# A change to a kernel

A Trainium2 kernel in raw Bass. Each change is traced through the code before it is run; then its result is given, and at the end why.

## The inputs

From the reference program:

~~~python
D_MODEL = 1024
BATCH = 1
SEQ = 256
DEPTH = 2
CHUNK = 64
Q_BLOCK = 128
ROPE_THETA = 10000.0
EPS = 1e-6
HG_HEADS = 4
HG_DIM = 128
HG_WIDTH = HG_HEADS * HG_DIM
AT_HEADS = 8
AT_KV_HEADS = 2
AT_DIM = 64
AT_WIDTH = AT_HEADS * AT_DIM
KV_WIDTH = AT_KV_HEADS * AT_DIM
IDX_HEADS = 4
IDX_DIM = 64
TOPK_MAX = 256
EVEN_IN = 4 * HG_WIDTH + AT_WIDTH + 2 * KV_WIDTH + IDX_HEADS * IDX_DIM + IDX_DIM + IDX_HEADS
MIX_WIDTH = HG_WIDTH + AT_WIDTH
SSM_INNER = 2 * D_MODEL
SSM_HEAD_DIM = 64
SSM_HEADS = SSM_INNER // SSM_HEAD_DIM
SSM_GROUPS = 4
SSM_STATE = 128
SSM_CONV = 4
SSM_CONV_CH = SSM_INNER + 2 * SSM_GROUPS * SSM_STATE
ODD_IN = SSM_INNER + SSM_CONV_CH + SSM_HEADS
MOE_GROUPS = 4
MOE_PER_GROUP = 8
MOE_EXPERTS = MOE_GROUPS * MOE_PER_GROUP
MOE_TOPK = 2
MOE_FF = 512
N_EVEN = (DEPTH + 1) // 2
N_ODD = DEPTH // 2
kernel_name = "hybrid_hgrn2_dsa_mamba2_hmoe"
~~~

The reference program's inputs, by name, type and shape:

~~~text
x: float32 [1, 256, 1024]
mix_norm: float32 [2, 1024]
ffn_norm: float32 [2, 1024]
ev_w_in: float32 [1, 1024, 3140]
hg_lb_logits: float32 [2, 512]
hg_out_norm: float32 [1, 512]
at_q_norm: float32 [1, 64]
at_k_norm: float32 [1, 64]
ev_w_out: float32 [1, 1024, 1024]
od_w_in: float32 [1, 1024, 5152]
od_conv_w: float32 [1, 4, 3072]
od_conv_b: float32 [1, 3072]
od_dt_bias: float32 [1, 32]
od_A_log: float32 [1, 32]
od_D: float32 [1, 32]
od_out_norm: float32 [1, 2048]
od_w_out: float32 [1, 2048, 1024]
moe_wg: float32 [2, 1024, 4]
moe_bg: float32 [2, 4]
moe_we: float32 [2, 1024, 32]
moe_be: float32 [2, 32]
moe_w1: float32 [2, 32, 1024, 512]
moe_w3: float32 [2, 32, 1024, 512]
moe_w2: float32 [2, 32, 512, 1024]
~~~

## The kernel

This version passes the check below. Parts that the changes do not touch are left out, as marked.

~~~python
import numpy as np
D, S, P = 1024, 256, 128
KT = D // P
NT = S // P
RING, EXTRA = 7, 3
SWDGE_BYTES = 512
UNIT = 4096
EPS = 1e-6
NEG = -1.0e30
GONE = -3.0e38
MARK = 3.0e38
HG = 4
TOPK = 64
EXPERTS, GROUP, CAP, FF = 32, 4, 32, 512
NGROUPS = EXPERTS // GROUP
ROUNDS = S // CAP
MIX_UNITS = (9, 15)
STEP_UNITS = 3 * GROUP
SSM_H, SSM_G = 32, 4
PAIRS, NL = 16, 4
ORDER = [(e, part) for e in range(GROUP) for part in range(3)]
# ... lines 22 to 31 left out
S_VEC, S_FG, S_WR, S_BR, S_QK, S_DT, S_DSK, S_END = 0, 180, 196, 772, 844, 972, 980, 1012
# ... lines 33 to 62 left out
def build(nc, A, out):
    import concourse.bass as bass
# ... lines 65 to 67 left out
    ALU, ACT, AX = mybir.AluOpType, mybir.ActivationFunctionType, mybir.AxisListType
    ctx = ExitStack()
    with ctx:
        def sb(name, shape, dt=f32, c=ctx):
            return c.enter_context(nc.sbuf_tensor(name, shape, dt))
        def sem(name):
            return ctx.enter_context(nc.semaphore(name))
        class Chain:
            def __init__(self, eng, s, base=0):
                self.eng, self.s, self.base, self.n = eng, s, base, 0
            def put(self, ins):
                self.n += 1
                ins.then_inc(self.s, 1)
            def wait(self):
                self.eng.wait_ge(self.s, self.base + self.n)
            def link(self, ins):
                self.put(ins)
                self.wait()
# ... lines 86 to 88 left out
        ones = sb("ones", [P, 256])
# ... lines 90 to 97 left out
        ident = con[:, C_ID:C_ID + P]
        mask3 = con[:, C_M3:C_M3 + 384]
        strict = con[:, C_STRICT:C_STRICT + P]
        adm = con[:, C_ADM:C_ADM + 512].rearrange("p (a s) -> p a s", a=2)
        cs = con[:, C_CS:C_CS + 128].rearrange("p (a s) -> p a s", a=2)
        iota = con[:, C_IOTA:C_IOTA + 32]
# ... lines 104 to 106 left out
        fg = small[:, S_FG:S_FG + 16].rearrange("p (l k) -> p l k", l=2)
# ... lines 108 to 112 left out
        bank = [ctx.enter_context(nc.psum_tensor(f"bank{i}", [P, 512], f32)) for i in range(8)]
# ... lines 114 to 151 left out
            cT = sb("cT", [P, SSM_G, S], c=c)
            cbm = sb("cbm", [P, SSM_G, 3 * P], c=c)
            bs = sb("bs", [P, 2, S], c=c)
            rsb = sb("rsb", [P, S], c=c)
            dg = sb("dg", [P, NT, P], c=c)
            dnat = sb("dnat", [P, NT, 2, 32], c=c)
            dch_ = sb("dch_", [P, 16], c=c)
            cumT = sb("cumT", [P, S], c=c)
            dtT = sb("dtT", [P, S], c=c)
            sq_row = sb("sq_row", [P, 3, S], c=c)
            part32 = sb("part32", [P, 1], c=c)
        dtmp = xd[:, 0, :].rearrange("p (n t) -> p n t", n=8)
        lw = xn[:, :, :].rearrange("p a d -> p (a d)")[:, 0:384 * NL].rearrange("p (n t) -> p n t", n=NL)
        def yT(g, k):
# ... lines 166 to 172 stand in the diff
            gtab = sb("gtab", [P, ROUNDS * NGROUPS, 8], c=c)
            extra2 = sb("extra2", [P, UNIT], c=c)
            extra0 = sb("extra0", [P, UNIT], c=c)
            sel = sb("sel", [P, 8, CAP], c=c)
            sg = sb("sg", [P, 2, P], c=c)
            he = sb("he", [P, 2, P], c=c)
            heT = sb("heT", [P, 2, P], c=c)
            lg = sb("lg", [P, NT, 36], c=c)
            gp = sb("gp", [P, NT, 16], c=c)
            gr = sb("gr", [P, NT, 16], c=c)
            ep = sb("ep", [P, NT, 40], c=c)
# ... lines 184 to 190 stand in the diff
        in_con, in_lvl, in_sm = sem("in_con"), sem("in_lvl"), sem("in_sm")
        in_xT, in_x = sem("in_xT"), sem("in_x")
        full = [[sem(f"full{l}_{s}") for s in range(RING + EXTRA)] for l in range(2)]
        mixed = [sem("mixed0")]
        used = [sem(f"used{l}") for l in range(2)]
        rw_ok, xn_ok, hT_ps, hT_v, hT_a = (sem(n) for n in ("rw_ok", "xn_ok", "hT_ps", "hT_v", "hT_a"))
        sq_ok, rms_ok = sem("sq_ok"), sem("rms_ok")
        zero_ok = sem("zero_ok")
        x_new, wr_ok = sem("x_new"), sem("wr_ok")
        dch, ach = sem("dch"), sem("ach")
        e_out, e_dve, e_half, half_ps, sg_ok = sem("e_out"), sem("e_dve"), sem("e_half"), sem("half_ps"), sem("sg_ok")
        rs_ps = sem("rs_ps")
        rot_ok, rot_ps, rot_t = sem("rot_ok"), sem("rot_ps"), sem("rot_t")
        ix_ps, ix_rel, ix_ok, lb_in, lb_ex = sem("ix_ps"), sem("ix_rel"), sem("ix_ok"), sem("lb_in"), sem("lb_ex")
# ... lines 205 to 218 left out
        rt_ps, rt_in, rt_ex, rt_sel, rk_ps, rt_ok, lg_ok, ga_ok, tab_ok, acc = (sem(n) for n in
            ("rt_ps", "rt_in", "rt_ex", "rt_sel", "rk_ps", "rt_ok", "lg_ok", "ga_ok", "tab_ok", "acc"))
        names = ("s_ok", "pg_ok", "ga_ps", "xt_ok", "pt_ps", "pt_ok", "si_ok", "he_ok", "ht_ps", "ht_ok", "dh_ps", "yv_ok", "ya_ok", "scat")
# ... lines 222 to 250 left out
        def _(sp):
# ... lines 252 to 255 left out
            def moe_unit(layer, x_, part, e):
                sp.dma_start(moe_memory(layer, x_, part), moew[layer, bass.ds(e, 1), part, :, :].rearrange("e p c -> (e p) c")) \
# ... lines 258 to 265 left out
            for layer in range(2):
# ... lines 267 to 283 left out
                for step, (e, part) in NEXT:
                    if (e, part) in SECOND:
                        sp.wait_ge(used[layer], step * STEP_UNITS + finished(*SHARED[e, part]))
                    else:
                        sp.wait_ge(used[layer], finished(*SHARED.get((e, part), (e, part))))
                    moe_unit(layer, e, part, step * GROUP + e)
                sp.wait_ge(rt_ok, layer + 1)
                last_step = sp.value_load(rounds[0:1, 2 + layer:3 + layer], min_val=NGROUPS - 1, max_val=ROUNDS * NGROUPS - 1)
                with sp.Fori(1, last_step) as i:
                    for e, part in ORDER:
# ... lines 294 to 297 left out
                        moe_unit(layer, e, part, ((i + 1) % NGROUPS) * GROUP + e)
# ... lines 299 to 304 left out
        def _(pe):
            mm, tr = nc.tensor.matmul, nc.tensor.transpose
            def turnover(b, n):
                for _ in range(n):
                    mm(bank[b][:, :], zero_b[:, 0:P], zero_b, start=True, stop=True)
            def loaded(layer, unit):
                pe.wait_ge(full[layer][slot_of(layer, unit)], full_at(layer, unit))
            def raw_transposes(n):
                for t in range(NT):
                    pe.wait_ge(x_new, HT_NEW[n] + 2 * t + 2)
                    for k in range(KT):
                        last = tr(bank[HT_BANK[n] + 2 * t + k // 4][:, P * (k % 4):P * (k % 4) + P], x[:, t, P * k:P * k + P], ident)
                        if k % 4 == 3:
                            last.then_inc(hT_ps, 1)
            def rows_half(unit, t, b):
                n = EVEN[unit][1]
                w = wslot(0, unit, n)
                for k in range(KT):
                    last = mm(bank[b][:, 0:n], hT[:, k, P * t:P * t + P], w[:, k, :], start=(k == 0), stop=(k == KT - 1))
                return last
            def cols_half(unit, c2, b):
                w = wslot(0, unit, 512)
                for c in (2 * c2, 2 * c2 + 1):
                    for k in range(KT):
                        last = mm(bank[b][:, 256 * (c % 2):256 * (c % 2) + 256], w[:, k, P * c:P * c + P],
                                  hT[:, k, :], start=(k == 0), stop=(k == KT - 1))
                return last
            def head_transposes(pairs):
                for s_ in pairs:
                    for t in range(NT):
                        last = tr(bank[4 + s_ // 2][:, 256 * (s_ % 2) + P * t:256 * (s_ % 2) + P * t + P],
                                  rb[:, t, 2 * s_:2 * s_ + 2, :].rearrange("p h d -> p (h d)"), ident)
                    if s_ % 2 or s_ == 4:
# ... lines 338 to 350 left out
            for t in range(NT):
                last = mm(bank[5][:, P * t:P * t + P], ones[:, 0:P], dg0[:, t, :], start=True, stop=True)
# ... lines 353 to 364 left out
            for t in range(NT):
                n = P * (t + 1)
                for h in range(4):
                    r0 = 64 * (h % 2)
                    last = mm(bank[4 + 2 * t + h % 2][:, n * (h // 2):n * (h // 2) + n], tt_[r0:r0 + 64, 5 + h // 2, P * t:P * t + P],
# ... lines 370 to 393 left out
            def score(b):
# ... lines 395 to 399 left out
                for m, h in enumerate(heads):
                    r0, o = 64 * (h // 4), m % (len(heads) // 2)
                    last = mm(bank[4 + h // 4][:, n * o:n * o + n], tt_[r0:r0 + 64, h % 4, P * t:P * t + P],
                              tt_[r0:r0 + 64, 4, 0:n], start=True, stop=True)
                last.then_inc(ql_ps, 1)
            def turn(b):
                pe.wait_ge(at_exp, b + 1)
                for j in range(8):
                    last = tr(bank[6 + j // 4][:, P * (j % 4):P * (j % 4) + P], pr[:, P * j:P * j + P], ident)
                    if j % 4 == 3:
                        last.then_inc(at_tps, 1)
            def value(b):
                t, heads = BATCHES[b]
                pe.wait_ge(at_t, 2 * (b + 1))
                for m, h in enumerate(heads):
                    for s_ in range(t + 1):
                        j = m * (t + 1) + s_
                        last = mm(bank[4][:, 64 * m:64 * m + 64], pT[:, P * j:P * j + P], av[:, s_, 64 * (h // 4):64 * (h // 4) + 64],
                                  start=(s_ == 0), stop=(s_ == t))
                last.then_inc(pv_ps, 1)
            def level(v):
# ... lines 421 to 426 left out
                for t in range(NT if v < 8 else 1):
                    for h in range(HG):
                        o = bank[t][:, P * h:P * h + P]
                        if v == 0:
                            last = mm(o, kk[:, h, P * t:P * t + P], qT[:, h, P * t:P * t + P], start=True, stop=True)
                        else:
                            e, tq = xe[:, v % 2, h, :], t if v < 8 else 1
                            last = mm(o, e[:, P * t:P * t + P], e[:, P * tq:P * tq + P], start=True, stop=True)
                last.then_inc(lv_ps, 1)
            def hgrn_sum(_):
                pe.wait_ge(e_half, 4)
                pe.wait_ge(lv_ok, 9)
                for t in range(NT):
                    for h in range(HG):
                        for s_ in range(t + 1):
                            w = aX[:, h, :] if s_ < t else aT[:, t, h, :]
                            last = mm(bank[2 + t][:, P * h:P * h + P], w, vv[:, s_, P * h:P * h + P], start=(s_ == 0), stop=(s_ == t))
# ... lines 444 to 446 left out
            def out_transposes(u, src):
                for b in (2 * u, 2 * u + 1):
                    for i in range(2):
                        for t in range(NT):
                            k = 2 * (b % 2) + i
                            last = tr(bank[4 + b][:, 256 * i + P * t:256 * i + P * t + P], src[:, t, P * k:P * k + P], ident)
                    last.then_inc(mo_ps[0], 1)
            def out_product(u):
# ... lines 455 to 457 left out
                for t in range(NT):
                    for k in range(4):
                        for h in range(2):
                            last = mm(bank[2 * t + h][:, :], hT[:, 4 * OUT_BLOCKS[0][u] + k, P * t:P * t + P], w[:, k, 512 * h:512 * h + 512],
# ... lines 462 to 473 left out
            def moe(layer, n):
                m = M[layer]
                raw_transposes(n)
                pe.wait_ge(wr_ok, 1)
                for t in range(NT):
                    for k in range(KT):
                        if k % 4 == 0:
                            pe.wait_ge((hT_v, hT_a)[k // 4], 2 + 2 * n + t + 1)
                        last = mm(bank[4 * layer][:, 36 * t:36 * t + 36], hT[:, k, P * t:P * t + P], wr[:, layer, k, :], start=(k == 0), stop=(k == KT - 1))
                last.then_inc(rt_ps, 1)
                for a in (1, 2, 3, 0):
                    if a == 0:
                        pe.wait_ge(lg_ok, 2 * layer + 2)
                    mm(bank[a][:, :], zero_b[:, 0:P], zero_b, start=True, stop=False)
                turnover(7, 9)
# ... lines 489 to 501 stand in the diff
                                last = mm(bank[6 + half_][:, P * (k % 4):P * (k % 4) + P], xn[:, t, P * k:P * k + P],
                                          sel[:, 4 * t:4 * t + 4, :].rearrange("p e c -> p (e c)"), start=(t == 0), stop=(t == NT - 1))
                        last.then_inc(m["ga_ps"], 1)
                    def gates(pair):
                        pe.wait_ge(m["pg_ok"], i + 1)
# ... lines 507 to 513 stand in the diff
                        pe.wait_ge(full[layer][moe_slot(layer, e, part)], i * more + first)
                        w = moe_memory(layer, e, part).rearrange("p (w k f) -> p k w f", k=4, w=2)
                        for k in range(4):
                            for j in range(4):
                                last = mm(bank[4 + e % 2][32 * j:32 * j + 32, 0:256], xT[:, 4 * part + k, CAP * e:CAP * e + CAP],
                                          w[:, k, :, 256 * (j // 2) + j % 2:256 * (j // 2) + 256:2], start=(part == 0 and k == 0), stop=(part == 1 and k == 3))
                        last.then_inc(used[layer], 1)
                    def turn(e):
                        pe.wait_ge(m["he_ok"], i * 4 + e + 1)
                        if e:
                            pe.wait_ge(m["yv_ok"], i * 4 + e)
                        tr(bank[6][:, 0:P], he[:, e % 2, :], ident).then_inc(m["ht_ps"], 1)
                    def down(e):
                        first, more = moe_full(layer, e, 2)
# ... lines 528 to 531 left out
                        w = moe_memory(layer, e, 2).rearrange("p (k n) -> p k n", k=4)
                        for h in range(2):
                            for j in range(4):
                                last = mm(bank[6 + h][32 * j:32 * j + 32, :], heT[:, e % 2, CAP * j:CAP * j + CAP],
                                          w[:, j, 512 * h:512 * h + 512], start=True, stop=True)
                            last.then_inc(*((m["dh_ps"], 1), (used[layer], 1))[h])
                    def scatter(e):
                        closed = end and e == GROUP - 1
                        for h in range(2):
                            pe.wait_ge(m[("yv_ok", "ya_ok")[h]], i * 4 + e + 1)
                            for t in range(NT):
                                last = mm(bank[2 * t + h][:, :], pgT[:, e, t, :], ys[:, e % 2, 512 * h:512 * h + 512], start=False, stop=closed)
                                if closed:
                                    last.then_inc(acc, 1)
# ... lines 546 to 555 stand in the diff
                    turn(0); down(0)
                    up(1, 0); up(1, 1); scatter(0); turn(1); down(1)
# ... lines 558 to 564 stand in the diff
                    step(i, False)
                step(last_step, True)
            moe(0, 1)
            for h in range(2):
                for t in range(NT):
                    pe.wait_ge(x_new, 4 + 2 * h + t + 1)
                    for k in range(4 * h, 4 * h + 4):
                        last = tr(bank[4 + k // 2][:, 256 * (k % 2) + P * t:256 * (k % 2) + P * t + P], x[:, t, P * k:P * k + P], ident)
                        if t == 1:
                            last.then_inc(h2_ps, 1)
            def proj_tile(u, q):
                w = wslot(1, PROJ[u], 512)
                if q == 0:
                    loaded(1, PROJ[u])
# ... lines 579 to 586 left out
                for k in range(KT):
                    if u == 0 and q == 0:
                        pe.wait_ge(h2_raw, k + 1)
                    last = mm(o, w[:, k, P * q:P * q + P], (h2 if u else hT)[:, k, :], start=(k == 0), stop=(k == KT - 1))
                last.then_inc(pr_ps, 1)
            def scale_rows():
                pe.wait_ge(dg_ok, 2)
                for t in range(NT):
                    last = mm(bank[7][:, P * t:P * t + P], ones[:, 0:P], dg[:, t, :], start=True, stop=True)
                last.then_inc(rb_ps, 1)
            def dt_product():
                loaded(1, 1)
                w = wslot(1, 1, 32)
                for k in range(KT):
                    for q in range(4):
                        last = mm(bank[6][32 * q:32 * q + 32, 0:S], w[:, k, :], hT[:, k, :], start=(k == 0), stop=(k == KT - 1))
                last.then_inc(dt_ps, 1)
            def dt_rows():
                pe.wait_ge(dt_ok, 1)
                for t in range(NT):
                    mm(bank[5][:, 64 * t:64 * t + 32], dtT[0:32, P * t:P * t + P], ident[0:32, 0:32], start=True, stop=True)
                    last = mm(bank[5][:, 64 * t + 32:64 * t + 64], cumT[0:32, P * t:P * t + P], ident[0:32, 0:32], start=True, stop=True)
                last.then_inc(dn_ps, 1)
            def cb_product(g):
# ... lines 611 to 617 left out
                mm(bank[7][:, 0:S], bT[:, g, 0:P], cT[:, g, :], start=True, stop=True)
                mm(bank[7][:, S:S + P], bT[:, g, P:S], cT[:, g, P:S], start=True, stop=True).then_inc(cb_ps, 1)
            def xs_rows(g, t):
# ... lines 621 to 625 left out
                for c in range(4):
                    last = tr(bank[7][:, P * c:P * c + P], xsT[:, 4 * g + c, P * t:P * t + P], ident)
                last.then_inc(xs_ps, 1)
            def cum_rows(p):
# ... lines 630 to 633 left out
                for w in range(2):
                    r, h = 32 * w, 2 * p + w
                    last = mm(bank[4 + w][:, 0:S], ident[r:r + 32, r + h:r + h + 1].to_broadcast([32, P]),
                              cumT[r:r + 32, :], start=True, stop=True)
                last.then_inc(cu_ps, 1)
            def y_pair(p):
# ... lines 640 to 643 left out
                for s_ in range(NT):
                    for w in range(2):
                        h, l_ = 2 * p + w, lw[:, (2 * p + w) % NL, :]
                        last = mm(bank[6][64 * w:64 * w + 64, P * s_:S], xd[:, s_, 64 * h:64 * h + 64],
                                  l_[:, S * s_:S + P * s_], start=(s_ == 0), stop=(s_ == 1))
                last.then_inc(yy_ps, 1)
            def square_rows(g):
# ... lines 651 to 657 left out
                for q in range(4):
                    last = mm(bank[7][32 * q:32 * q + 32, 0:S], ones[:, 0:32], zz[:, 4 * (g % 2) + q, :], start=True, stop=True)
                last.then_inc(sa_ps, 1)
            def square_sums(groups):
                pe.wait_ge(sa_ok, groups[-1] + 1)
                for g in groups:
                    for t in range(NT):
                        last = mm(bank[7][:, S + 2 * g + t:S + 2 * g + t + 1], sq_row[:, g % 3, P * t:P * t + P], part32[:, :], start=True, stop=True)
                last.then_inc(sb_ps, 1)
            def out_tile(g, t, ks):
# ... lines 668 to 681 left out
                for k in ks:
                    for h in range(2):
                        last = mm(bank[4 * (g % 2) + 2 * t + h][:, :], yT(g, k)[:, P * t:P * t + P], w[:, k, 512 * h:512 * h + 512],
# ... lines 685 to 725 left out
        def _(act):
# ... lines 727 to 809 left out
            def moe(layer, n):
# ... lines 811 to 822 left out
                def step(i):
                    for b in range(2):
                        act.wait_ge(m["pt_ps"], i * 2 + b + 1)
                        fn(pgT[:, 2 * b:2 * b + 2, :, :], bank[5 + b][:, :], ACT.Copy).then_inc(m["pt_ok"], 1)
                    def silu(e):
                        act.wait_ge(used[layer], i * STEP_UNITS + finished(e, 1))
                        fn(sg[:, e % 2, :], bank[4 + e % 2][:, 0:P], ACT.Silu).then_inc(m["si_ok"], 1)
                    def take(e):
                        act.wait_ge(used[layer], i * STEP_UNITS + finished(e, 2))
                        if e >= 2:
                            act.wait_ge(m["scat"], i * 4 + e - 1)
                        fn(ys[:, e % 2, 512:1024], bank[7][:, :], ACT.Copy).then_inc(m["ya_ok"], 1)
                    for e in range(GROUP):
                        silu(e)
                        take(e)
                step(0)
                act.wait_ge(rt_ok, layer + 1)
                nr = act.value_load(rounds[0:1, layer:layer + 1], min_val=1, max_val=ROUNDS)
                with act.Fori(1, nr * NGROUPS) as i:
                    step(i)
# ... lines 843 to 936 left out
        def _(pool):
            g = nc.gpsimd
            pool.wait_ge(b_ok, 1)
            for v in range(1, 9):
                if v >= 3:
                    pool.wait_ge(lv_x, v - 2)
                b_, e_ = halves(bb[:, :, :], v), halves(ee[:, v % 2, :, :], v)
                ref = b_[:, :, 0, half(v) - 1:half(v)].to_broadcast([P, b_.shape[1], half(v)])
                g.tensor_tensor(e_[:, :, 0, :], ref, b_[:, :, 0, :], ALU.subtract)
                g.tensor_tensor(e_[:, :, 1, :], b_[:, :, 1, :], ref, ALU.subtract).then_inc(ex_in, 1)
            for m, layer in zip(M, range(2)):
                for source, tab in ((3, rtab), (2, gtab)):
                    pool.wait_ge(ga_ok, 3 * layer + 3)
                    for t in range(NT):
                        dst = tab[:, :, 4 * t:4 * t + 4].rearrange("p (r g) e -> p r g e", r=ROUNDS)
                        src = s32[:, source, t, :].rearrange("p (g e) -> p g e", g=NGROUPS).unsqueeze(1).to_broadcast([P, ROUNDS, NGROUPS, 4])
                        if source == 2:
                            g.tensor_copy(dst, src).then_inc(tab_ok, 1)
                        else:
                            g.tensor_tensor(dst, src, thr1.unsqueeze(2).unsqueeze(3).to_broadcast([P, ROUNDS, NGROUPS, 4]), ALU.subtract).then_inc(tab_ok, 1)
        @block.vector
        def _(dve):
            v_ = nc.vector
            ch = Chain(dve, dch)
            tt, ts, stt = v_.tensor_tensor, v_.tensor_scalar, v_.scalar_tensor_tensor
            bc = lambda a, shape: a.to_broadcast(shape)
            def newton(y, y0, var, tmp, done=None):
                ch.link(tt(tmp, y0, y0, ALU.mult))
                ch.link(tt(tmp, tmp, var, ALU.mult))
                ch.link(ts(tmp, tmp, -0.5, 1.5, ALU.mult, ALU.add))
# ... lines 967 to 970 left out
            def root(y, y0, var, tmp, n, done=None):
                bits = st[:, :].bitcast(i32)
                ch.link(ts(bits[:, y0:y0 + n], bits[:, var:var + n], -0.5, 1597463007.0, ALU.mult, ALU.add))
# ... lines 974 to 982 left out
            v_.memset(ones[:, :], 1.0)
            dve.wait_ge(in_xT, 16)
            dve.wait_ge(in_sm, 16)
            for k in range(4):
                ts(hT[:, k, :], hT[:, k, :], vT[:, V_MIX + k:V_MIX + k + 1], None, ALU.mult).then_inc(hT_v, 1)
            l0, l1 = vT[:, V_LB:V_LB + 4], vT[:, V_LB + 4:V_LB + 8]
            ch.link(tt(lbv[:, 16:20], l0, l1, ALU.max))
            ch.put(tt(lbv[:, 0:4], l0, lbv[:, 16:20], ALU.subtract))
            tt(lbv[:, 4:8], l1, lbv[:, 16:20], ALU.subtract).then_inc(lb_in, 1)
            ch.put(v_.memset(aT[:, :, :, :], 0.0))
# ... lines 993 to 996 left out
            ch.link(ts(lbv[:, 32:36], lbv[:, 28:32], -1.0, 1.0, ALU.mult, ALU.add))
# ... lines 998 to 1002 left out
            ch.link(ts(st[:, 2:4], st[:, 0:2], 1.0 / D, EPS, ALU.mult, ALU.add))
# ... lines 1004 to 1007 left out
            for t in range(NT):
                ts(dg0[:, t, :], ident, st[:, 8 + t:9 + t], None, ALU.mult).then_inc(rw_ok, 1)
            def rope(t, h0, h1):
                n = h1 - h0
                a1, a2 = rb[:, t, h0:h1, 0:32], rb[:, t, h0:h1, 32:64]
                cos, sin = bc(cs[:, t:t + 1, 0:32], [P, n, 32]), bc(cs[:, t:t + 1, 32:64], [P, n, 32])
                r = lambda m: rt[:, m, 0:32 * n].rearrange("p (h d) -> p h d", h=n)
                ch.put(tt(r(0), a1, cos, ALU.mult))
                ch.put(tt(r(1), a2, sin, ALU.mult))
                ch.put(tt(r(2), a2, cos, ALU.mult))
                ch.link(tt(r(3), a1, sin, ALU.mult))
                ch.link(tt(a1, r(0), r(1), ALU.subtract))
# ... lines 1020 to 1024 left out
            ch.put(ts(iw[:, :, :], iw[:, :, :], 0.125, None, ALU.mult))
            for l in range(2):
                for k in range(KT):
                    last = ts(wr[:, l, k, :], wr[:, l, k, :], vT[:, V_FFN + 8 * l + k:V_FFN + 8 * l + k + 1], None, ALU.mult)
# ... lines 1029 to 1032 left out
            for c in range(2):
                last = tt(lb_[:, 2 * c:2 * c + 2, :], bank[2 + c][:, :].rearrange("p (h t) -> p h t", h=2),
                          bc(rsb0.unsqueeze(1), [P, 2, S]), ALU.mult)
            last.then_inc(e_dve, 1)
            dve.wait_ge(sg_ok, 2)
            for h in range(HG):
                last = ts(lb_[:, h, :], lb_[:, h, :], lbv[:, 32 + h:33 + h], lbv[:, 28 + h:29 + h], ALU.mult, ALU.add)
            last.then_inc(f_lin, 1)
            for h in range(HG):
                last = ts(kk[:, h, :], kk[:, h, :], lbv[:, 32 + h:33 + h], None, ALU.mult)
            last.then_inc(k_ok, 1)
            dve.wait_ge(f_log, 1)
            for h in range(HG):
                last = v_.tensor_tensor_scan(bb[:, h, :], ones[:, :], lb_[:, h, :], 0.0, ALU.mult, ALU.add)
            last.then_inc(b_ok, 1)
            ch.wait()
            for t in range(NT):
                n = P * (t + 1)
                dve.wait_ge(ix_rel, t + 1)
                s_ = sc[:, t, 0:n]
                ch.link(ts(s_, rl[:, 0, 0:n], iw[:, t, 0:1], None, ALU.mult))
                for h in range(1, 4):
                    ch.link(stt(s_, rl[:, h, 0:n], iw[:, t, h:h + 1], s_, ALU.mult, ALU.add))
                tt(wk[:, t, 0:n], s_, adm[:, t, 0:n], ALU.add).then_inc(ix_ok, 1)
            def norms(_):
                sq = rt[:, :, :].rearrange("p a n -> p (a n)")[:, 0:1280].rearrange("p (a h d) -> p a h d", a=2, h=10)
                dve.wait_ge(e_out, 3)
                for t in range(NT):
                    ch.put(tt(sq[:, t, :, :], rb[:, t, 0:10, :], rb[:, t, 0:10, :], ALU.mult))
                ch.wait()
                ch.link(v_.tensor_reduce(st[:, 16:36].rearrange("p (a h) -> p a h", a=2), sq, AX.X, ALU.add))
                ch.link(ts(st[:, 16:36], st[:, 16:36], 1.0 / 64, EPS, ALU.mult, ALU.add))
                bits = st[:, :].bitcast(i32)
                ch.link(ts(bits[:, 36:56], bits[:, 16:36], -0.5, 1597463007.0, ALU.mult, ALU.add))
                for _ in range(3):
                    newton(st[:, 36:56], st[:, 36:56], st[:, 16:36], rt[:, 3, 0:20])
                for t in range(NT):
                    h10 = rb[:, t, 0:10, :]
                    ch.link(tt(h10, h10, bc(st[:, 36 + 10 * t:46 + 10 * t].unsqueeze(2), [P, 10, 64]), ALU.mult))
                    ch.put(tt(rb[:, t, 0:8, :], rb[:, t, 0:8, :], bc(qkn[:, 0:1, :], [P, 8, 64]), ALU.mult))
                    ch.link(tt(rb[:, t, 8:10, :], rb[:, t, 8:10, :], bc(qkn[:, 1:2, :], [P, 2, 64]), ALU.mult))
            def rotate(t):
                rope(t, 0, 10)
            def query(_):
                dve.wait_ge(mixed[0], 5)
                for c in range(2):
                    last = tt(qT[:, 2 * c:2 * c + 2, :], bank[c][:, :].rearrange("p (h t) -> p h t", h=2),
                              bc(rsb0.unsqueeze(1), [P, 2, S]), ALU.mult)
                last.then_inc(e_dve, 1)
            def top_keys(t):
# ... lines 1083 to 1087 left out
                ch.link(ts(sc[:, t, 0:P * (t + 1)], w, GONE, NEG, ALU.not_equal, ALU.mult))
            def take_level(v):
# ... lines 1090 to 1093 left out
                for t in range(NT):
                    ins = v_.copy_predicated(aT[:, t, :, :], lvl[:, v:v + 1, :].to_broadcast([P, HG, P]),
                                             bank[t][:, :].rearrange("p (h t) -> p h t", h=HG))
                ins.then_inc(lv_ok, 1)
                dve.wait_ge(lv_ok, v + 1)
            def mix(v):
# ... lines 1100 to 1105 left out
                e_, x_ = halves(ee[:, v % 2, :, :], v), halves(xe[:, v % 2, :, :], v)
                tt(x_[:, :, 0, :], halves(kk[:, :, :], v)[:, :, 0, :], e_[:, :, 0, :], ALU.mult)
                tt(x_[:, :, 1, :], halves(qT[:, :, :], v)[:, :, 1, :], e_[:, :, 1, :], ALU.mult).then_inc(lv_x, 1)
            def score(b):
# ... lines 1110 to 1112 left out
                for m, h in enumerate(heads):
                    o = m % (nh // 2)
                    ch.put(v_.tensor_tensor_reduce(out=pr[:, n * m:n * m + n], in0=bank[4 + h // 4][:, n * o:n * o + n], in1=sc[:, t, 0:n],
                                                   scale=0.125, scalar=-3.0e38, op0=ALU.add, op1=ALU.max, accum_out=sm[:, b, m:m + 1]))
                ch.wait()
                ts(sm[:, b, 8:8 + nh], sm[:, b, 0:nh], -1.0, None, ALU.mult).then_inc(at_max, 1)
            def value(b):
# ... lines 1120 to 1125 left out
                tt(dst, bank[4][:, 0:64 * nh].rearrange("p (v h d) -> p v h d", v=2, h=nh // 2),
                   bc(sm[:, b, 24:24 + nh].rearrange("p (v h) -> p v h", v=2).unsqueeze(3), [P, 2, nh // 2, 64]), ALU.mult).then_inc(at_o, 1)
# ... lines 1128 to 1133 left out
                {"level": take_level, "mix": mix, "keys": top_keys, "norms": norms, "rope": rotate, "query": query, "score": score,
                 "value": value, "sum": hgrn_sum}[kind](n)
            sqv = kk[:, :, :].rearrange("p h t -> p (h t)").rearrange("p (a n) -> p a n", a=2)
            dve.wait_ge(ov_ok, 2)
            ch.link(tt(sqv, ov, ov, ALU.mult))
            ch.link(v_.tensor_reduce(st[:, 24:32], sqv.rearrange("p a (h d) -> p (a h) d", h=4), AX.X, ALU.add))
            ch.link(ts(st[:, 16:24], st[:, 24:32], 1.0 / P, EPS, ALU.mult, ALU.add))
            root(44, 36, 16, 52, 8)
            dve.wait_ge(gg_ok, 1)
            ch.link(tt(ov, ov, gg[:, :, :], ALU.mult))
            for t in range(NT):
                ins = tt(xn[:, t, 0:512].rearrange("p (h d) -> p h d", h=4), ov[:, t, :].rearrange("p (h d) -> p h d", h=4),
                         bc(st[:, 44 + 4 * t:48 + 4 * t].unsqueeze(2), [P, 4, P]), ALU.mult)
            ins.then_inc(on_ok, 1)
# ... lines 1148 to 1153 stand in the diff
                    dve.wait_ge(hT_ps, 4 * n - 4 + 2 * t + 1)
                    v_.tensor_copy(hT[:, 0:4, P * t:P * t + P], bank[HT_BANK[n] + 2 * t][:, :].rearrange("p (k t) -> p k t", k=4)).then_inc(hT_v, 1)
                dve.wait_ge(sq_ok, HT_SQ[n] + 2)
                ch.link(ts(st[:, 2:4], st[:, 0:2], 1.0 / D, EPS, ALU.mult, ALU.add))
                root(8, 6, 2, 10, 2, (rms_ok, 1))
                dve.wait_ge(rms_ok, layer + 1)
                dve.wait_ge(rt_ps, layer + 1)
                ch.wait()
                for t in range(NT):
                    stt(lg[:, t, :], bank[4 * layer][:, 36 * t:36 * t + 36], st[:, 8 + t:9 + t], br[:, layer, :], ALU.mult, ALU.add).then_inc(lg_ok, 1)
                dve.wait_ge(lg_ok, 2 * layer + 2)
                ch.link(v_.tensor_copy(gp[:, :, 8:12], lg[:, :, 0:4]))
                for t in range(NT):
                    ch.put(v_.max(m8[:, 0, t, :], gp[:, t, :]))
                ch.wait()
                ch.link(v_.tensor_copy(m8[:, 1, :, 0:1], m8[:, 0, :, 0:1]))
# ... lines 1170 to 1181 stand in the diff
                ch.link(v_.tensor_copy(m8[:, 3, :, 0:2], m8[:, 2, :, 0:2]))
                for t in range(NT):
                    ch.put(v_.match_replace(er[:, t, :], m8[:, 3, t, :], ep[:, t, :], MARK))
                ch.wait()
                ts(s32[:, 0, :, :], er[:, :, 8:40], MARK, None, ALU.is_equal).then_inc(rt_sel, 1)
                for t in range(NT):
# ... lines 1188 to 1221 stand in the diff
                ch.put(v_.tensor_copy(rounds[:, layer:layer + 1], rr[:, 1:2]))
                v_.tensor_copy(rounds[:, 2 + layer:3 + layer], rr[:, 2:3]).then_inc(rt_ok, 1)
# ... lines 1224 to 1233 stand in the diff
                    def turned(e):
                        dve.wait_ge(m["ht_ps"], i * 4 + e + 1)
                        v_.tensor_copy(heT[:, e % 2, :], bank[6][:, 0:P]).then_inc(m["ht_ok"], 1)
                    def take(e):
                        dve.wait_ge(m["dh_ps"], i * 4 + e + 1)
                        if e >= 2:
                            dve.wait_ge(m["scat"], i * 4 + e - 1)
                        v_.tensor_copy(ys[:, e % 2, 0:512], bank[6][:, :]).then_inc(m["yv_ok"], 1)
                    for e in range(GROUP):
                        gate(e)
                        turned(e)
                        take(e)
                step(0)
                nr = dve.value_load(rounds[0:1, layer:layer + 1], min_val=1, max_val=ROUNDS)
                dve.wait_ge(tab_ok, 4 * layer + 4)
                with dve.Fori(1, nr * NGROUPS) as i:
                    tt(sel[:, :, :], bc(rtab[:, bass.ds(i, 1), :].rearrange("p a e -> p (a e)").unsqueeze(2), [P, 8, CAP]),
# ... lines 1251 to 1259 stand in the diff
                        dve.wait_ge(acc, 4 * layer + 2 * h + t + 1)
                        y = x[:, t, 512 * h:512 * h + 512]
                        tt(y, y, bank[2 * t + h][:, :], ALU.add).then_inc(x_new, 1)
            moe(0, 1)
            dve.wait_ge(x_new, 8)
            for t in range(NT):
                v_.tensor_tensor_reduce(out=xn[:, t, :], in0=x[:, t, :], in1=x[:, t, :], scale=1.0, scalar=0.0,
                                        op0=ALU.mult, op1=ALU.add, accum_out=st[:, t:t + 1]).then_inc(sq_ok, 1)
            dve.wait_ge(sq_ok, 6)
            ch.link(ts(st[:, 2:4], st[:, 0:2], 1.0 / D, EPS, ALU.mult, ALU.add))
            root(8, 6, 2, 10, 2)
            for t in range(NT):
                ts(dg[:, t, :], ident, st[:, 8 + t:9 + t], None, ALU.mult).then_inc(dg_ok, 1)
            v_.memset(part32[:, :], 1.0 / 32)
            v_.tensor_copy(dch_[0:64, :], dsk[0:64, :].rearrange("p (c w) -> p w c", w=2)[:, 0, :])
            ch.put(v_.tensor_copy(dch_[64:128, :], dsk[64:128, :].rearrange("p (c w) -> p w c", w=2)[:, 1, :]))
# ... lines 1276 to 1283 left out
            def conv(c):
# ... lines 1285 to 1294 left out
                ch.link(stt(dst[:, 1:S], src[:, 0:S - 1], w(2), dst[:, 1:S], ALU.mult, ALU.add))
                ch.link(stt(dst[:, 2:S], src[:, 0:S - 2], w(1), dst[:, 2:S], ALU.mult, ALU.add))
                stt(dst[:, 3:S], src[:, 0:S - 3], w(0), dst[:, 3:S], ALU.mult, ALU.add).then_inc(cv_ok, 1)
            def step_sizes():
                dve.wait_ge(dt_ps, 1)
                ch.link(tt(dtmp[:, 7, :], bank[6][:, 0:S], rsb[:, :], ALU.mult))
                ch.link(ts(dtmp[:, 0, :], dtmp[:, 7, :], dts[:, 0:1], None, ALU.add))
                ch.link(ts(dtmp[:, 5, :], dtmp[:, 0, :], -1.0, None, ALU.mult))
                ts(dtmp[:, 6, :], dtmp[:, 0, :], 0.0, None, ALU.max).then_inc(al_in, 1)
                tt(dtmp[:, 1, :], dtmp[:, 0, :], dtmp[:, 5, :], ALU.min).then_inc(dt_b, 1)
                dve.wait_ge(al_ex, 1)
                ch.link(ts(dts[:, 3:4], dts[:, 2:3], -1.0, None, ALU.mult))
                dve.wait_ge(dt_e, 1)
                ts(dtmp[:, 3, :], dtmp[:, 2, :], 1.0, None, ALU.add).then_inc(dt_b, 1)
                dve.wait_ge(dt_b, 2)
                ch.link(ts(dtmp[:, 5, :], dtmp[:, 3, :], 1.0, None, ALU.subtract))
                ch.link(tt(dtmp[:, 5, :], dtmp[:, 2, :], dtmp[:, 5, :], ALU.subtract))
# ... lines 1312 to 1317 left out
                ch.link(ts(dtmp[:, 7, :], dtT[:, :], dts[:, 3:4], None, ALU.mult))
                v_.tensor_tensor_scan(cumT[:, :], ones[:, :], dtmp[:, 7, :], 0.0, ALU.mult, ALU.add).then_inc(dt_ok, 1)
            def step_rows():
                dve.wait_ge(dn_ps, 1)
                b = bank[5][:, 0:128].rearrange("p (a w h) -> p a w h", a=2, w=2)
                ch.put(v_.tensor_copy(dnat[:, :, 0, :], b[:, :, 0, :]))
                ts(dnat[:, :, 1, :], b[:, :, 1, :], -1.0, None, ALU.mult).then_inc(dn_ok, 1)
                ch.wait()
# ... lines 1326 to 1330 left out
            def xs_take(g, t):
                dve.wait_ge(xs_ps, 2 * g + t + 1)
                tt(xd[:, t, 512 * g:512 * g + 512].rearrange("p (h d) -> p h d", h=8), bank[7][:, :].rearrange("p (h d) -> p h d", h=8),
                   bc(dnat[:, t, 0, 8 * g:8 * g + 8].unsqueeze(2), [P, 8, 64]), ALU.mult).then_inc(xs_ok, 1)
            def spread(p):
# ... lines 1336 to 1338 left out
                for w in range(2):
                    h = 2 * p + w
                    l_, b = lw[:, h % NL, :], bank[4 + w][:, 0:S]
                    ts(l_[:, 0:S], b, dnat[:, 0, 1, h:h + 1], 0.0, ALU.add, ALU.min)
                    ts(l_[:, S:S + P], b[:, P:S], dnat[:, 1, 1, h:h + 1], 0.0, ALU.add, ALU.min).then_inc(lx_ok, 1)
# ... lines 1344 to 1348 left out
            def y_add(p):
# ... lines 1350 to 1352 left out
                stt(y, y, dch_[:, p:p + 1], bank[6][:, 0:S], ALU.mult, ALU.add).then_inc(yy_ok, 1)
# ... lines 1354 to 1359 left out
            def y_scale(part):
                a, n = ((0, 6), (6, 2))[part]
                dve.wait_ge(sb_ps, part + 1)
                ts(st[:, 16 + a:16 + a + n], bank[7][:, S + a:S + a + n], 1.0 / 512, EPS, ALU.mult, ALU.add).then_inc(sb_ok, 1)
                dve.wait_ge(sb_ok, part + 1)
                root(44 + a, 36 + a, 16 + a, 52 + a, n)
            def out_add(g, t):
                dve.wait_ge(o_ps, 2 * g + t + 1)
                for h in range(2):
# ... lines 1369 to 1371 left out
                    stt(y, bank[4 * (g % 2) + 2 * t + h][:, :], st[:, 44 + 2 * g + t:45 + 2 * g + t], y, ALU.mult, ALU.add).then_inc(x_new, 1)
# ... lines 1373 to 1469 left out
def constants():
# ... lines 1471 to 1474 left out
    con[:, C_M3:C_M3 + 384] = np.concatenate([upto, np.ones((P, P)), upto], 1)
    con[:, C_STRICT:C_STRICT + P] = p[:, None] < p[None, :]
    for t in range(NT):
        q_chunk, k_chunk = (P * t + p) // 64, np.arange(S) // 64
        con[:, C_ADM + S * t:C_ADM + S * (t + 1)] = np.where(k_chunk[None, :] <= q_chunk[:, None], 0.0, NEG)
# ... lines 1480 to 1484 left out
    con[:, C_THR:C_THR + 8] = CAP * np.arange(8)
    con[:, C_THR + 8:C_THR + 16] = CAP * np.arange(8) + 1
    lvl = np.zeros((P, 8, P), np.int32)
    lvl[:, 0, :] = np.eye(P)
    for v in range(1, 8):
        half = 64 >> (v - 1)
        s_, t_ = p[:, None], p[None, :]
        lvl[:, v, :] = (s_ // (2 * half) == t_ // (2 * half)) & (s_ // half % 2 == 0) & (t_ // half % 2 == 1)
    return con, lvl
def in_units(w, cols):
    units = np.zeros((len(cols), P, UNIT), np.float32)
    for u, (c0, n) in enumerate(cols):
        units[u, :, 0:KT * n] = w[:, c0:c0 + n].reshape(KT, P, n).transpose(1, 0, 2).reshape(P, KT * n)
# ... lines 1498 to 1542 left out
~~~

## The check

Each version is built for the chip and then run in the instruction-level simulator with its race detector on. The run must end, and the outputs must be finite and agree with the reference within bounds. A version can fail by a data race, a semaphore race, a deadlock, NaN or inf, wrong values, a read of memory that it has not written, or a refusal by the build. The simulator fills memory that was never written with NaN and refuses most reads of bytes that still belong to an earlier tile.

## Change 1, to the kernel above

~~~diff
--- before.py
+++ after.py
@@ -166,7 +166,7 @@
             return xd[:, k // 2, 512 * g + 256 * (k % 2):512 * g + 256 * (k % 2) + 256]
         with ExitStack() as c:
             extra1 = sb("extra1", [P, UNIT], c=c)
-            pg = sb("pg", [P, NT, GROUP, 4, CAP], c=c)
+            pg = sb("pg", [P, NT, GROUP, CAP], c=c)
             xT = sb("xT", [P, KT, P], c=c)
             pgT = sb("pgT", [P, GROUP, NT, P], c=c)
             rtab = sb("rtab", [P, ROUNDS * NGROUPS, 8], c=c)
@@ -184,7 +184,7 @@
             er = sb("er", [P, NT, 40], c=c)
             m8 = sb("m8", [P, 4, NT, 8], c=c)
             arg = sb("arg", [P, NT, 36], c=c)
-            g4 = sb("g4", [P, 4, NT, 4], c=c)
+            g4 = sb("g4", [P, NT, 4], c=c)
             s32 = sb("s32", [P, 4, NT, 32], c=c)
             rr = sb("rr", [P, 32], c=c)
         ys = hT[:, :, :].rearrange("p k s -> p (k s)").rearrange("p (a n) -> p a n", a=2)
@@ -489,13 +489,14 @@
                 pe.wait_ge(rt_sel, layer + 1)
                 for t in range(NT):
                     for s_ in range(t + 1):
-                        mm(bank[5][:, 32 * t:32 * t + 32], strict if s_ == t else ones[:, 0:P], s32[:, 0, s_, :], start=(s_ == 0), stop=(s_ == t))
+                        last = mm(bank[5][:, 32 * t:32 * t + 32], strict if s_ == t else ones[:, 0:P], s32[:, 0, s_, :], start=(s_ == 0), stop=(s_ == t))
+                last.then_inc(rk_ps, 1)
                 for s_ in range(NT):
                     last = mm(bank[5][:, 64:96], ones[:, 0:P], s32[:, 0, s_, :], start=(s_ == 0), stop=(s_ == NT - 1))
                 last.then_inc(rk_ps, 1)
                 turnover(7, 11)
                 pe.wait_ge(xn_ok, 2 * n)
-                def step(i, end):
+                def step(i, end, begin=False):
                     def gather(half_):
                         for k in range(4 * half_, 4 * half_ + 4):
                             for t in range(NT):
@@ -507,7 +508,8 @@
                         for e in (2 * pair, 2 * pair + 1):
                             for t in range(NT):
                                 c0 = 256 * (e % 2) + P * t
-                                last = tr(bank[5 + pair][:, c0:c0 + P], pg[:, t, e, :, :].rearrange("p j c -> p (j c)"), ident)
+                                for j in range(4):
+                                    last = mm(bank[5 + pair][32 * j:32 * j + 32, c0:c0 + P], pg[:, t, e, :], ident, start=True, stop=True)
                         last.then_inc(m["pt_ps"], 1)
                     def up(e, part):
                         first, more = moe_full(layer, e, part)
@@ -546,10 +548,16 @@
                         if not closed:
                             last.then_inc(m["scat"], 1)
                     pe.wait_ge(m["s_ok"], i + 1)
-                    gather(0); gates(0)
-                    pe.wait_ge(m["xt_ok"], i * 2 + 1)
-                    up(0, 0)
-                    gather(1); gates(1)
+                    if begin:
+                        gather(0); gather(1)
+                        pe.wait_ge(m["xt_ok"], i * 2 + 1)
+                        up(0, 0)
+                        gates(0); gates(1)
+                    else:
+                        gather(0); gates(0)
+                        pe.wait_ge(m["xt_ok"], i * 2 + 1)
+                        up(0, 0)
+                        gather(1); gates(1)
                     pe.wait_ge(m["xt_ok"], i * 2 + 2)
                     up(0, 1)
                     pe.wait_ge(m["pt_ok"], i * 2 + 2)
@@ -558,7 +566,7 @@
                     up(2, 0); up(2, 1); scatter(1); turn(2); down(2)
                     up(3, 0); scatter(2); up(3, 1); turn(3); down(3)
                     scatter(3)
-                step(0, False)
+                step(0, False, True)
                 pe.wait_ge(rt_ok, layer + 1)
                 last_step = pe.value_load(rounds[0:1, 2 + layer:3 + layer], min_val=NGROUPS - 1, max_val=ROUNDS * NGROUPS - 1)
                 with pe.Fori(1, last_step) as i:
@@ -1148,6 +1156,10 @@
             residual(mo_acc[0])
             def moe(layer, n):
                 m = M[layer]
+                def rows(i, b):
+                    dve.wait_ge(m["ga_ps"], i * 2 + b + 1)
+                    tt(xT[:, 4 * b:4 * b + 4, :], bank[6 + b][:, :].rearrange("p (k c) -> p k c", k=4),
+                       bc(fg[:, layer, 4 * b:4 * b + 4].unsqueeze(2), [P, 4, P]), ALU.mult).then_inc(m["xt_ok"], 1)
                 for a in (gp[:, :, 0:8], gp[:, :, 12:16], ep[:, :, 0:8], m8[:, 1, :, :], m8[:, 3, :, :]):
                     ch.put(v_.memset(a, NEG))
                 for t in range(NT):
@@ -1170,12 +1182,10 @@
                 for t in range(NT):
                     ch.put(v_.match_replace(gr[:, t, :], m8[:, 1, t, :], gp[:, t, :], MARK))
                 ch.wait()
-                ch.link(ts(g4[:, 0, :, :], gr[:, :, 8:12], MARK, None, ALU.is_equal))
-                ch.link(ts(g4[:, 1, :, :], g4[:, 0, :, :], 1.0, -NEG, ALU.subtract, ALU.mult))
+                ch.link(ts(g4[:, :, :], gr[:, :, 8:12], MARK, NEG, ALU.not_equal, ALU.mult))
                 el = lg[:, :, 4:36].rearrange("p t (g e) -> p t g e", g=4)
                 e_ = ep[:, :, 8:40].rearrange("p t (g e) -> p t g e", g=4)
-                ch.link(tt(e_, el, bc(g4[:, 0, :, :].unsqueeze(3), [P, NT, 4, 8]), ALU.mult))
-                ch.link(tt(e_, e_, bc(g4[:, 1, :, :].unsqueeze(3), [P, NT, 4, 8]), ALU.add))
+                ch.link(tt(e_, el, bc(g4[:, :, :].unsqueeze(3), [P, NT, 4, 8]), ALU.add))
                 for t in range(NT):
                     ch.put(v_.max(m8[:, 2, t, :], ep[:, t, :]))
                 ch.wait()
@@ -1188,34 +1198,36 @@
                     ch.put(ts(arg[:, t, 0:4], lg[:, t, 0:4], m8[:, 0, t, 0:1], None, ALU.subtract))
                     ts(arg[:, t, 4:36], ep[:, t, 8:40], m8[:, 2, t, 0:1], None, ALU.subtract).then_inc(rt_in, 1)
                 dve.wait_ge(rt_sel, layer + 1)
+                dve.wait_ge(rk_ps, 2 * layer + 1)
+                rk = s32[:, 3, :, :]
+                stt(rk, bank[5][:, 0:64].rearrange("p (a e) -> p a e", a=2), 1.0, s32[:, 0, :, :], ALU.add, ALU.mult).then_inc(ga_ok, 1)
+                dve.wait_ge(ga_ok, 3 * layer + 1)
+                for t in range(NT):
+                    ins = stt(sel[:, 4 * t:4 * t + 4, :], bc(rk[:, t, 0:GROUP].unsqueeze(2), [P, GROUP, CAP]), 1.0,
+                              bc(iota.unsqueeze(1), [P, GROUP, CAP]), ALU.subtract, ALU.is_equal)
+                ins.then_inc(m["s_ok"], 1)
                 dve.wait_ge(rt_ex, layer + 1)
                 red = lambda o, a: ch.link(v_.tensor_reduce(o, a, AX.X, ALU.add))
                 red(st[:, 16:18], arg[:, :, 0:4])
                 red(st[:, 18:20], arg[:, :, 4:36])
                 ch.link(v_.reciprocal(st[:, 20:24], st[:, 16:20]))
+                rows(0, 0)
                 for t in range(NT):
                     ch.put(stt(s32[:, 1, t, :], arg[:, t, 4:36], st[:, 22 + t:23 + t], s32[:, 0, t, :], ALU.mult, ALU.mult))
                 ch.wait()
                 red(st[:, 24:26], s32[:, 1, :, :])
+                rows(0, 1)
                 ch.link(v_.reciprocal(st[:, 26:28], st[:, 24:26]))
                 ch.link(tt(st[:, 28:30], st[:, 26:28], st[:, 20:22], ALU.mult))
                 for t in range(NT):
                     ts(s32[:, 2, t, :], s32[:, 1, t, :], st[:, 28 + t:29 + t], None, ALU.mult).then_inc(ga_ok, 1)
-                dve.wait_ge(rk_ps, layer + 1)
-                rk = s32[:, 3, :, :]
-                stt(rk, bank[5][:, 0:64].rearrange("p (a e) -> p a e", a=2), 1.0, s32[:, 0, :, :], ALU.add, ALU.mult).then_inc(ga_ok, 1)
                 dve.wait_ge(ga_ok, 3 * layer + 3)
-                for t in range(NT):
-                    ins = stt(sel[:, 4 * t:4 * t + 4, :], bc(rk[:, t, 0:GROUP].unsqueeze(2), [P, GROUP, CAP]), 1.0,
-                              bc(iota.unsqueeze(1), [P, GROUP, CAP]), ALU.subtract, ALU.is_equal)
-                ins.then_inc(m["s_ok"], 1)
-                ch.put(v_.tensor_reduce(rr[:, 0:1], bank[5][:, 64:96], AX.X, ALU.max))
                 dve.wait_ge(m["s_ok"], 1)
                 for t in range(NT):
-                    ins = tt(pg[:, t, :, :, :], bc(sel[:, 4 * t:4 * t + 4, :].unsqueeze(2), [P, GROUP, 4, CAP]),
-                             bc(s32[:, 2, t, 0:GROUP].unsqueeze(2).unsqueeze(3), [P, GROUP, 4, CAP]), ALU.mult)
+                    ins = tt(pg[:, t, :, :], sel[:, 4 * t:4 * t + 4, :], bc(s32[:, 2, t, 0:GROUP].unsqueeze(2), [P, GROUP, CAP]), ALU.mult)
                 ins.then_inc(m["pg_ok"], 1)
-                ch.wait()
+                dve.wait_ge(rk_ps, 2 * layer + 2)
+                ch.link(v_.tensor_reduce(rr[:, 0:1], bank[5][:, 64:96], AX.X, ALU.max))
                 ch.link(ts(rr[:, 8:16], thr, rr[:, 0:1], None, ALU.is_lt))
                 ch.link(v_.tensor_reduce(rr[:, 1:2], rr[:, 8:16], AX.X, ALU.add))
                 ch.link(ts(rr[:, 2:3], rr[:, 1:2], float(NGROUPS), -1.0, ALU.mult, ALU.add))
@@ -1224,10 +1236,6 @@
                 dve.wait_ge(rt_ok, layer + 1)
                 ch.wait()
                 def step(i):
-                    for b in range(2):
-                        dve.wait_ge(m["ga_ps"], i * 2 + b + 1)
-                        tt(xT[:, 4 * b:4 * b + 4, :], bank[6 + b][:, :].rearrange("p (k c) -> p k c", k=4),
-                           bc(fg[:, layer, 4 * b:4 * b + 4].unsqueeze(2), [P, 4, P]), ALU.mult).then_inc(m["xt_ok"], 1)
                     def gate(e):
                         dve.wait_ge(m["si_ok"], i * 4 + e + 1)
                         tt(he[:, e % 2, :], sg[:, e % 2, :], bank[4 + e % 2][:, P:2 * P], ALU.mult).then_inc(m["he_ok"], 1)
@@ -1251,9 +1259,11 @@
                        bc(iota.unsqueeze(1), [P, 8, CAP]), ALU.is_equal).then_inc(m["s_ok"], 1)
                     dve.wait_ge(m["s_ok"], i + 1)
                     for t in range(NT):
-                        gt = gtab[:, bass.ds(i, 1), 4 * t:4 * t + 4].rearrange("p a e -> p (a e)").unsqueeze(2).unsqueeze(3)
-                        ins = tt(pg[:, t, :, :, :], bc(sel[:, 4 * t:4 * t + 4, :].unsqueeze(2), [P, GROUP, 4, CAP]), bc(gt, [P, GROUP, 4, CAP]), ALU.mult)
+                        gt = gtab[:, bass.ds(i, 1), 4 * t:4 * t + 4].rearrange("p a e -> p (a e)").unsqueeze(2)
+                        ins = tt(pg[:, t, :, :], sel[:, 4 * t:4 * t + 4, :], bc(gt, [P, GROUP, CAP]), ALU.mult)
                     ins.then_inc(m["pg_ok"], 1)
+                    rows(i, 0)
+                    rows(i, 1)
                     step(i)
                 for h in range(2):
                     for t in range(NT):
~~~

### Trace

1. Hunks in order.
- `pg` loses its axis of 4, becoming [P, NT, GROUP, CAP].
- `g4` becomes [P, NT, 4].
- PE routing: `rk_ps` now gets two increments per layer, one after the rank products (bank 5, columns 0:64) and one after the counts (bank 5, columns 64:96). `step` gains `begin`.
- `gates`: one transpose becomes four matmuls, into partitions 32j:32j+32 of bank 5 or 6.
- `step` body: with `begin`, both gathers come first, then `up(0, 0)`, then both gates. `step(0, False, True)` uses it.
- DVE: `rows(i, b)` is split out (banks 6 and 7, `ga_ps`, `xt_ok`).
- Group masking goes from mult and add to one add.
- Ranks and `sel` move before the softmax sums; `rows(0, 0)` and `rows(0, 1)` are threaded in; the reduce of bank 5 columns 64:96 moves after `pg_ok`.
- `rows` leaves `step` and enters the loop before `step(i)`.

2. Spaces and shapes. Both tiles shrink. `pg[:, t, e, :]` is [128, 32], stationary with K=128 and M=32; `ident` is the moving [128, 128]; the output is [32, 128] at partitions 0, 32, 64 or 96. That equals the old transpose of a 4-fold repeat: row 32j+c holds column c of `pg`. Each `start=True` clears bits only on its own quadrant of the bank, and nothing accumulates there. The PSUM page of the Trainium skill gives the zero region as bank × quadrants written and says that data is not cleared, so the t=0 columns survive the t=1 matmuls. The four outputs are column tiles, legal in one bank. The values agree.

3. Masking. `g4` is now (gr != MARK) * NEG: 0 for the chosen group, -1e30 otherwise. `el + 0` is `el`; `el - 1e30` rounds to -1e30 in fp32. Before, it was el*0 + (0-1)*1e30 = -1e30. `g4[:, :, :].unsqueeze(3)` broadcasts to [P, NT, 4, 8]. Same numbers, linked by `ch.link`.

4. Counts on `ga_ok`. For layer 0 the rank stt gives 1, and the two gate writes give 2 and 3. `dve.wait_ge(ga_ok, 3 * layer + 1)` can only be met by the rank stt, since the gate writes come later on the same queue. Pool still waits for 3 (6 in layer 1), reading `s32` 3 and 2 after all three. `rk_ps`: 1, 2 in layer 0 and 3, 4 in layer 1; the waits are 2*layer+1 and 2*layer+2. Consistent.

5. Progress. Does `rows(0, 1)` on DVE hang the first step? PE after `s_ok` = 1 issues gather(0) and gather(1) with no wait printed between them, so `ga_ps` reaches 2 without `pg_ok`. DVE passes both rows, then writes `pg`. PE passes `xt_ok` >= 1, does `up(0, 0)`, and waits at gates for `pg_ok`, which DVE reaches. In the loop at i=1 DVE raises `s_ok` and `pg_ok` before `rows(1, 0)`; PE runs gather(0), gates(0), waits for `xt_ok` 3, then gather(1), and `rows(1, 1)` follows. The last step has the same order. No cycle.

6. Bank 6 in the begin step. gates(1) writes bank 6, where gather(0) left its rows. `rows(0, 0)` reads it and raises `xt_ok` to 1, and PE has waited for that before `up(0, 0)`. This closes on `pe.wait_ge(m["xt_ok"], i * 2 + 1)`. Bank 7 is read by `rows(0, 1)`; `up(0, 1)` comes after `xt_ok` 2.

7. Bank 5 at the ranks. PE raises `rk_ps` to 1 with the last rank matmul and goes straight on to `mm(bank[5][:, 64:96], ones[:, 0:P], s32[:, 0, s_, :], ...)`, two matmuls with no wait in front. DVE, let go by `dve.wait_ge(rk_ps, 2 * layer + 1)`, runs the stt reading `bank[5][:, 0:64]`. The columns are disjoint, so the bytes do not overlap and the cleared bits do not hurt data. But both touch bank 5 on all four quadrants, and nothing orders the DVE read against the count matmuls. The PSUM page says that a TensorE write and a VectorE read on the same bank × quadrant collide even at disjoint columns. Before the change there was one `rk_ps` increment, after the counts, so the read came after every write. This is a bank conflict.

8. Bank 5 at the counts. Who keeps columns 64:96 until the reduce has read them? DVE's order is now: the `pg` products with `ins.then_inc(m["pg_ok"], 1)`, then `dve.wait_ge(rk_ps, 2 * layer + 2)`, then the reduce of `bank[5][:, 64:96]`. PE's order is: gathers, `xt_ok` >= 1, `up(0, 0)`, then gates(0), whose wait is `pe.wait_ge(m["pg_ok"], i + 1)`. With e=0, t=0, c0 is 0, and the four matmuls write bank 5 columns 0:128 over all partitions, columns 64:96 included. `pg_ok` rises when the last `pg` product completes, before the reduce has run. The `xt_ok` wait was met by `rows(0, 0)`, earlier still. `up(0, 0)` waits on a weight load, which says nothing about DVE. PE's next wait on `rt_ok`, which would follow the reduce, comes only after step 0. So nothing orders this read before this overwrite: the same bytes, two engines. In the old order the reduce stood ahead of the `pg` products on DVE's queue, and `pg_ok` covered it.

9. Consequence of step 8. If PE wins, the maximum is taken over gate values rather than counts, `rr` becomes small and the round count is wrong. The unordered pair exists whatever the timing.

10. Remaining places. In the loop, `rows(i, 0)` overwrites `xT` after `ga_ps` of step i, which PE raises after all its up matmuls of step i-1 in program order. `sel` and `pg` are rewritten at the loop's head as before, under waits partly in left-out lines. `rows` reads `fg`, whose printed load is unchanged.

11. Weighing. The two unordered pairs on bank 5 found in steps 7 and 8 stand: rank read against count matmuls (conflict by bank, met first), and count read against the gate matmuls (overlap in bytes). Both occur in layer 0 already, and no printed wait closes either. Wrong values would only be a timing-dependent sequel. The forecast is a data race.

Verdict before the run: it fails with a data race (chance of passing: 4 in 100).

### Result

The version failed with a data race.

~~~text
PsumBankConflict: PSUM bank conflict (core 0): DVE READ(bank5) and the earlier PE WRITE(bank5) both use PSUM bank 5, partitions 0-31, and nothing orders them: the earlier instruction is PE instruction #421 and engine DVE is only synchronized with PE instructions through #419.
Prior Instruction I-985 :  PE Matmult out=[dt.float32@bank5_set+64:[[512, 128], [1, 32]]] in=[dt.float32@s32_set+32:[[256, 128], [1, 32]], dt.float32@ones_set:[[256, 128], [1, 128]]] start_tensor_calc=False stop_tensor_calc=True tile_size=(128, 128) tile_position=(0, 0)  update:S[rk_ps]++1
Current Instruction I-4728 : DVE TensorScalarPtr wait:S[rk_ps]>=1 out=[dt.float32@s32_set+192:[[256, 128], [1, 64]]] in=[dt.float32@bank5_set:[[512, 128], [1, 64]], 1, dt.float32@s32_set:[[256, 128], [1, 64]]] op0=AluOpType.add reverse0=False op1=AluOpType.mult reverse1=False apply_transpose=False is_tensor_scalar_addr=False is_scalar_tensor_tensor=True is_tensor_tensor_scan=False negate_second_output=False  update:S[ga_ok]++1
~~~

## Trying a fix

Step 7 found this. PE #421, the last count matmul into bank 5 columns 64:96, races the rank stt, whose `rk_ps` wait covers PE only through #419. The repair tried orders counts after that read, and also mends step 8: the count reduce again precedes `pg_ok`.

~~~diff
--- before.py
+++ after.py
@@ -492,4 +492,5 @@
                         last = mm(bank[5][:, 32 * t:32 * t + 32], strict if s_ == t else ones[:, 0:P], s32[:, 0, s_, :], start=(s_ == 0), stop=(s_ == t))
                 last.then_inc(rk_ps, 1)
+                pe.wait_ge(ga_ok, 3 * layer + 1)
                 for s_ in range(NT):
                     last = mm(bank[5][:, 64:96], ones[:, 0:P], s32[:, 0, s_, :], start=(s_ == 0), stop=(s_ == NT - 1))
@@ -1223,10 +1224,11 @@
                     ts(s32[:, 2, t, :], s32[:, 1, t, :], st[:, 28 + t:29 + t], None, ALU.mult).then_inc(ga_ok, 1)
                 dve.wait_ge(ga_ok, 3 * layer + 3)
+                dve.wait_ge(rk_ps, 2 * layer + 2)
+                ch.put(v_.tensor_reduce(rr[:, 0:1], bank[5][:, 64:96], AX.X, ALU.max))
                 dve.wait_ge(m["s_ok"], 1)
                 for t in range(NT):
                     ins = tt(pg[:, t, :, :], sel[:, 4 * t:4 * t + 4, :], bc(s32[:, 2, t, 0:GROUP].unsqueeze(2), [P, GROUP, CAP]), ALU.mult)
                 ins.then_inc(m["pg_ok"], 1)
-                dve.wait_ge(rk_ps, 2 * layer + 2)
-                ch.link(v_.tensor_reduce(rr[:, 0:1], bank[5][:, 64:96], AX.X, ALU.max))
+                ch.wait()
                 ch.link(ts(rr[:, 8:16], thr, rr[:, 0:1], None, ALU.is_lt))
                 ch.link(v_.tensor_reduce(rr[:, 1:2], rr[:, 8:16], AX.X, ALU.add))
~~~

The rank stt alone can bring `ga_ok` to 3 * layer + 1, and the later gate increments are ordered after it, so PE writes the counts only after the rank read. The reduce again stands before the `pg` products, so `pg_ok` covers it. No cycle arises: `rk_ps` is raised before PE's new wait, and the second increment needs nothing later from DVE. The remaining risk is a fault behind left-out lines, such as memory reuse with the smaller tiles. Chance of passing: 87 in 100.

The patched version failed with a data race.

~~~text
RaceCondition: Single-core race (core 0)
WRITE(zz) without proper synchronization with prior op WRITE(extra0) that updates full1_7 to 16, but this WRITE only waited on full1_7 >= 0. The prior op is SDMA packets on HWDGE queue of SP (qSPDynamicHW) engines 0,1,2,3,4,5,6,7,8,9,10,11,12,13,14,15 (#129 on engine 0).
Prior Instruction I-302 :  SP DMACopy wait:S[lm_ok]>=32 out=[dt.float32@extra0_set:[[4096, 128], [1, 4096]]] in=[dt.float32@in_moe_units_set+51904512:[[4096, 128], [1, 4096]]] queue=qSPDynamicHW mode=Copy oob_is_err=True cce_op=AluOpType.bypass single_packet=False ant_dge_precooked=True  update:S[full1_7]+=16
Current Instruction I-4071 : ACT Activation wait:S[pr_ps]>=38 out=[dt.float32@zz_set+1280:[[2048, 128], [1, 256]]] in=[dt.float32@bank2_set+256:[[512, 128], [1, 256]], 0, 1, 0] func=ActivationFunctionType.Silu  update:S[z_ok]++1
~~~

### A second try, on top of the first

The first fault is gone: the bank 5 pair no longer shows, and one that it hid does. ACT's Silu into `zz` overlaps SP's load of `extra0`, guarded by `lm_ok` >= 32; no wait of ACT covers `full1_7`. Shrinking `pg` from 2 * 4 * 4 * 32 = 1024 floats per partition to 256 moves all tensors after it, `extra2` and `extra0` included, down by 768. Likely `zz` ended where `extra0` began: its row has 2048 floats, 2048 - 768 = 1280, exactly the flagged write's offset. The `lm_ok` wait evidently does not order the load against `zz`. A repair must give `extra0` its old address. Unused space after `pg` does so without touching waits in left-out lines. `g4` likewise moves `s32` and `rr` by 32 - 8 = 24 floats, so it gets the same.

~~~diff
--- before.py
+++ after.py
@@ -168,4 +168,5 @@
             extra1 = sb("extra1", [P, UNIT], c=c)
             pg = sb("pg", [P, NT, GROUP, CAP], c=c)
+            sb("pg_gap", [P, NT * GROUP * 3 * CAP], c=c)
             xT = sb("xT", [P, KT, P], c=c)
             pgT = sb("pgT", [P, GROUP, NT, P], c=c)
@@ -186,4 +187,5 @@
             arg = sb("arg", [P, NT, 36], c=c)
             g4 = sb("g4", [P, NT, 4], c=c)
+            sb("g4_gap", [P, 3 * NT * 4], c=c)
             s32 = sb("s32", [P, 4, NT, 32], c=c)
             rr = sb("rr", [P, 32], c=c)
~~~

The gaps take 768 and 24 floats per partition, so every tensor after `pg` and `g4` regains its earlier address, and the total equals that of the version that passed. `extra0` then leaves `zz` alone, and no wait or count changes. The run had already reached the second layer's projections with the first repair in place. What remains is a further fault in the second layer's MoE, whose code the first layer has already run. Chance of passing: 91 in 100.

The patched version passed the check.

The run confirms that the wait on `ga_ok` and the gaps cure both faults in the simulator (not run on a chip); neither the moved reduce nor `g4_gap` was tested alone. Where `zz` ended was a guess at left-out lines; the pass bears out that the load at its old address no longer races with `zz`, not the exact end. Given up: the space saved by `pg` and `g4`, the later place of the count reduce, and the overlap of the counts and `turnover(7, 11)` with the rank read. The second try's "A repair must give `extra0` its old address" is too strict: holding the load until `zz` is done would order the two as well.

## Why change 1 failed

The PSUM skill page decides the first fault: two engines in one bank and quadrant at once collide, disjoint columns included; on a chip, if the two overlap in time, an error is raised and the read mostly returns wrong data. Formerly the one `rk_ps` increment followed the counts.

For the second, a wait orders the load only after the work that the wait covers, which was enough for the old addresses: shrinking a tile can bring a prefetched buffer onto memory still in use. The old size of `pg` kept them apart.

The trace in hindsight. The forecast of a data race was right, and step 7 decided it, with the pair and the bank that the message names.

Step 2 says "Both tiles shrink" and goes no further: it misses that the tensors allocated behind them move, the fault that the first try's run showed. Step 11 counts two unordered pairs on bank 5 and leaves that fault out.

Step 9 goes too far in "the round count is wrong": a positive gate value below 1 gives one round, which is right whenever no expert holds more than `CAP` = 32 tokens; a larger load or a zero maximum gives a wrong count. A zero is easily met, since `rounds[0:1, ...]` is read at partition 0, whose row holds the gate of one slot, in one token's column, and zeros elsewhere.

Step 10 is false in "waits partly in left-out lines": the DVE loop is printed whole and has no wait before `sel`. The protection is `take(3)` of the step before, waiting on `dh_ps`, which PE raises after that step's gathers and gates. The same step calls the load of `fg` printed; only its view of `small` and `dve.wait_ge(in_sm, 16)` are.

Step 8 holds against the code, but no run showed that pair: the first try mended it together with the first fault, and the patched version keeps that.

To carry over. When a semaphore increment is moved earlier or split so that a reader starts sooner, check which later matmuls on the same PE queue still write the bank being read in a quadrant that is read, disjoint columns included. When a PSUM read moves later, check that the increment that releases the bank's next writer still comes after it. When a tile changes size, check what the tensors allocated after it now overlap, above all those that a DMA fills early.
